# Reworked final projection and norm tail (last two output chunks together), plus start-up and layer-1 scheduling tweaks

A Trainium2 kernel in Tile, reviewed for correctness before it was run.

## The reference

~~~python
import jax
import jax.numpy as jnp
from jax import lax
import numpy as np
D_MODEL = 1024
BATCH = 1
SEQ = 512
DEPTH = 2
HEAD_DIM = 64
N_HEADS = D_MODEL // HEAD_DIM
SB_HEADS = N_HEADS // 2
NSA_HEADS = N_HEADS - SB_HEADS
NSA_KV_GROUPS = 2
FOX_HEADS = N_HEADS
CMP_LEN = 32
CMP_STRIDE = 16
SEL_LEN = 64
SEL_TOP = 16
WINDOW = 512
N_BRANCH = 3
Q_BLOCK = 128
ROPE_THETA = 500000.0
ROT_DIM = HEAD_DIM // 4
D_FF = 256 * ((8 * D_MODEL // 3 + 255) // 256)
CONV_WIDTH = 3
NORM_EPS = 1e-6
N_EVEN = (DEPTH + 1) // 2
N_ODD = DEPTH // 2
SB_W = SB_HEADS * HEAD_DIM
NSA_QW = NSA_HEADS * HEAD_DIM
NSA_KVW = NSA_KV_GROUPS * HEAD_DIM
EVEN_SPLITS = (SB_W, SB_W, SB_W, NSA_QW) + (NSA_KVW,) * 6 + (NSA_HEADS * N_BRANCH,)
EVEN_IN = sum(EVEN_SPLITS)
FOX_W = FOX_HEADS * HEAD_DIM
ODD_SPLITS = (FOX_W, FOX_W, FOX_W, FOX_HEADS)
ODD_IN = sum(ODD_SPLITS)
kernel_name = 'hybrid_stickbreak_nsa_fox_convffn'
def rmsnorm(x, g):
    x32 = x.astype(jnp.float32)
    y = x32 * lax.rsqrt(jnp.mean(x32 * x32, axis=-1, keepdims=True) + NORM_EPS)
    return y.astype(x.dtype) * g
def split_cols(h, sizes):
    offs = np.cumsum(sizes)[:-1].tolist()
    return jnp.split(h, offs, axis=-1)
def partial_rope(x, pos):
    half = ROT_DIM // 2
    inv_freq = ROPE_THETA ** (-(jnp.arange(half, dtype=jnp.float32) * 2.0 / ROT_DIM))
    ang = pos[:, None] * inv_freq[None, :]
    cos = jnp.cos(ang)[None, :, None, :].astype(x.dtype)
    sin = jnp.sin(ang)[None, :, None, :].astype(x.dtype)
    x1 = x[..., :half]
    x2 = x[..., half:ROT_DIM]
    return jnp.concatenate([x1 * cos - x2 * sin, x1 * sin + x2 * cos, x[..., ROT_DIM:]], axis=-1)
def masked_softmax(s, mask):
    s = jnp.where(mask, s, -jnp.inf)
    m = jnp.max(s, axis=-1, keepdims=True)
    m = jnp.where(jnp.isfinite(m), m, 0.0)
    e = jnp.where(mask, jnp.exp(s - m), 0.0)
    d = jnp.sum(e, axis=-1, keepdims=True)
    return e / jnp.where(d > 0, d, 1.0)
def sweep_query_blocks(fn, seq):
    out = lax.map(fn, jnp.arange(seq // Q_BLOCK))
    nb, bsz, q, nh, dh = out.shape
    return jnp.moveaxis(out, 0, 1).reshape(bsz, nb * q, nh, dh)
def stick_breaking_attention(q, k, v):
    bsz, seq, nh, dh = q.shape
    scale = dh ** -0.5
    kpos = jnp.arange(seq)
    def block(i):
        q0 = i * Q_BLOCK
        qb = lax.dynamic_slice_in_dim(q, q0, Q_BLOCK, axis=1)
        tpos = q0 + jnp.arange(Q_BLOCK)
        z = jnp.einsum('bqhd,bshd->bhqs', qb, k, preferred_element_type=jnp.float32) * scale
        mask = kpos[None, :] < tpos[:, None]
        log_keep = jnp.where(mask, jax.nn.log_sigmoid(-z), 0.0)
        after = lax.cumsum(log_keep, axis=3, reverse=True) - log_keep
        a = jnp.where(mask, jnp.exp(jax.nn.log_sigmoid(z) + after), 0.0)
        return jnp.einsum('bhqs,bshd->bqhd', a.astype(v.dtype), v)
    return sweep_query_blocks(block, seq)
def forgetting_attention(q, k, v, log_f):
    bsz, seq, nh, dh = q.shape
    scale = dh ** -0.5
    kpos = jnp.arange(seq)
    cum = jnp.transpose(jnp.cumsum(log_f, axis=1), (0, 2, 1))
    def block(i):
        q0 = i * Q_BLOCK
        qb = lax.dynamic_slice_in_dim(q, q0, Q_BLOCK, axis=1)
        cq = lax.dynamic_slice_in_dim(cum, q0, Q_BLOCK, axis=2)
        tpos = q0 + jnp.arange(Q_BLOCK)
        s = jnp.einsum('bqhd,bshd->bhqs', qb, k, preferred_element_type=jnp.float32) * scale
        s = s + (cq[..., :, None] - cum[..., None, :])
        p = masked_softmax(s, kpos[None, :] <= tpos[:, None])
        return jnp.einsum('bhqs,bshd->bqhd', p.astype(v.dtype), v)
    return sweep_query_blocks(block, seq)
def nsa_attention(q, k_cmp, v_cmp, k_slc, v_slc, k_win, v_win, gates, pos_k, pos_v, w_ck, w_cv):
    bsz, seq, nh, dh = q.shape
    ng = k_cmp.shape[2]
    rep = nh // ng
    scale = dh ** -0.5
    n_cmp = (seq - CMP_LEN) // CMP_STRIDE + 1
    c_start = jnp.arange(n_cmp) * CMP_STRIDE
    cidx = c_start[:, None] + jnp.arange(CMP_LEN)[None, :]
    def compress(t, pe, w):
        blocks = t[:, cidx] + pe[None, None, :, None, :]
        blocks = jnp.moveaxis(blocks, 3, 2).reshape(bsz, n_cmp, ng, CMP_LEN * dh)
        return blocks @ w
    cmp_end = c_start + CMP_LEN - 1
    kc = partial_rope(compress(k_cmp, pos_k, w_ck), cmp_end.astype(jnp.float32))
    vc = compress(v_cmp, pos_v, w_cv)
    n_sel = seq // SEL_LEN
    top = min(SEL_TOP, n_sel)
    ks = k_slc.reshape(bsz, n_sel, SEL_LEN, ng, dh).transpose(0, 3, 1, 2, 4)
    vs = v_slc.reshape(bsz, n_sel, SEL_LEN, ng, dh).transpose(0, 3, 1, 2, 4)
    sel_start = jnp.arange(n_sel) * SEL_LEN
    overlap = (c_start[:, None] < sel_start[None, :] + SEL_LEN) & (c_start[:, None] + CMP_LEN > sel_start[None, :])
    cmp_to_sel = overlap.astype(jnp.float32)
    blk = jnp.arange(n_sel)
    bi = jnp.arange(bsz)[:, None, None, None]
    gi = jnp.arange(ng)[None, :, None, None]
    kw = jnp.pad(k_win, ((0, 0), (WINDOW, 0), (0, 0), (0, 0)))
    vw = jnp.pad(v_win, ((0, 0), (WINDOW, 0), (0, 0), (0, 0)))
    def block(i):
        q0 = i * Q_BLOCK
        tpos = q0 + jnp.arange(Q_BLOCK)
        qb = lax.dynamic_slice_in_dim(q, q0, Q_BLOCK, axis=1).reshape(bsz, Q_BLOCK, ng, rep, dh)
        sc = jnp.einsum('bqgrd,bcgd->bgrqc', qb, kc, preferred_element_type=jnp.float32) * scale
        pc = masked_softmax(sc, cmp_end[None, :] <= tpos[:, None])
        o_cmp = jnp.einsum('bgrqc,bcgd->bqgrd', pc.astype(vc.dtype), vc)
        imp = jnp.einsum('bgrqc,cn->bgqn', pc, cmp_to_sel)
        cur = tpos // SEL_LEN
        causal = blk[None, :] <= cur[:, None]
        forced = (blk[None, :] == 0) | (blk[None, :] == cur[:, None]) | (blk[None, :] == cur[:, None] - 1)
        score = jnp.where(causal, jnp.where(forced, jnp.inf, imp), -jnp.inf)
        top_val, top_idx = lax.top_k(score, top)
        sel_ok = top_val > -jnp.inf
        kg = ks[bi, gi, top_idx]
        vg = vs[bi, gi, top_idx]
        kpos = top_idx[..., None] * SEL_LEN + jnp.arange(SEL_LEN)
        smask = sel_ok[..., None] & (kpos <= tpos[None, None, :, None, None])
        ss = jnp.einsum('bqgrd,bgqnld->bgrqnl', qb, kg, preferred_element_type=jnp.float32) * scale
        ps = masked_softmax(ss.reshape(bsz, ng, rep, Q_BLOCK, top * SEL_LEN),
                            smask.reshape(bsz, ng, 1, Q_BLOCK, top * SEL_LEN))
        ps = ps.reshape(bsz, ng, rep, Q_BLOCK, top, SEL_LEN)
        o_slc = jnp.einsum('bgrqnl,bgqnld->bqgrd', ps.astype(vg.dtype), vg)
        kwb = lax.dynamic_slice_in_dim(kw, q0, Q_BLOCK + WINDOW, axis=1)
        vwb = lax.dynamic_slice_in_dim(vw, q0, Q_BLOCK + WINDOW, axis=1)
        wpos = q0 - WINDOW + jnp.arange(Q_BLOCK + WINDOW)
        wmask = (wpos[None, :] >= 0) & (wpos[None, :] <= tpos[:, None]) & (wpos[None, :] > tpos[:, None] - WINDOW)
        sw = jnp.einsum('bqgrd,bkgd->bgrqk', qb, kwb, preferred_element_type=jnp.float32) * scale
        pw = masked_softmax(sw, wmask)
        o_win = jnp.einsum('bgrqk,bkgd->bqgrd', pw.astype(vwb.dtype), vwb)
        gb = lax.dynamic_slice_in_dim(gates, q0, Q_BLOCK, axis=1).reshape(bsz, Q_BLOCK, ng, rep, N_BRANCH)
        o = gb[..., 0:1] * o_cmp + gb[..., 1:2] * o_slc + gb[..., 2:3] * o_win
        return o.reshape(bsz, Q_BLOCK, nh, dh)
    return sweep_query_blocks(block, seq)
def even_mixer(h, w_in, pos_k, pos_v, w_ck, w_cv, w_out):
    bsz, seq, _ = h.shape
    sq, sk, sv, nq, kc, vc, ksl, vsl, kwn, vwn, g = split_cols(h @ w_in, EVEN_SPLITS)
    pos = jnp.arange(seq, dtype=jnp.float32)
    def heads(t):
        return t.reshape(bsz, seq, -1, HEAD_DIM)
    o_sb = stick_breaking_attention(heads(sq), heads(sk), heads(sv))
    o_nsa = nsa_attention(partial_rope(heads(nq), pos), heads(kc), heads(vc),
                          partial_rope(heads(ksl), pos), heads(vsl),
                          partial_rope(heads(kwn), pos), heads(vwn),
                          jax.nn.sigmoid(g.reshape(bsz, seq, NSA_HEADS, N_BRANCH)),
                          pos_k, pos_v, w_ck, w_cv)
    o = jnp.concatenate([o_sb.reshape(bsz, seq, SB_W), o_nsa.reshape(bsz, seq, NSA_QW)], axis=-1)
    return o @ w_out
def odd_mixer(h, w_in, b_f, w_out):
    bsz, seq, _ = h.shape
    q, k, v, f = split_cols(h @ w_in, ODD_SPLITS)
    log_f = jax.nn.log_sigmoid((f + b_f).astype(jnp.float32))
    o = forgetting_attention(q.reshape(bsz, seq, FOX_HEADS, HEAD_DIM),
                             k.reshape(bsz, seq, FOX_HEADS, HEAD_DIM),
                             v.reshape(bsz, seq, FOX_HEADS, HEAD_DIM), log_f)
    return o.reshape(bsz, seq, FOX_W) @ w_out
def conv_glu_ffn(h, w_in, conv_w, conv_b, w_out):
    a, b = jnp.split(h @ w_in, 2, axis=-1)
    taps = conv_w[:, None, :]
    a = lax.conv_general_dilated(a, taps, window_strides=(1,), padding=[(CONV_WIDTH - 1, 0)],
                                 dimension_numbers=('NWC', 'WIO', 'NWC'),
                                 feature_group_count=a.shape[-1]) + conv_b
    return (jax.nn.silu(a) * b) @ w_out
def setup_inputs(seed: int = 0) -> dict:
    key = jax.random.key(seed)
    k = jax.random.split(key, 17)
    def nrm(kk, shape, scale):
        return jax.random.normal(kk, shape, jnp.float32) * scale
    d = D_MODEL
    lc = CMP_LEN * HEAD_DIM
    return {
        'x': nrm(k[0], (BATCH, SEQ, d), 1.0),
        'attn_norm': 1.0 + nrm(k[1], (DEPTH, d), 0.02),
        'ffn_norm': 1.0 + nrm(k[2], (DEPTH, d), 0.02),
        'ev_w_in': nrm(k[3], (N_EVEN, d, EVEN_IN), d ** -0.5),
        'ev_cmp_pos_k': nrm(k[4], (N_EVEN, CMP_LEN, HEAD_DIM), 0.2),
        'ev_cmp_pos_v': nrm(k[5], (N_EVEN, CMP_LEN, HEAD_DIM), 0.2),
        'ev_cmp_w_k': nrm(k[6], (N_EVEN, lc, HEAD_DIM), lc ** -0.5),
        'ev_cmp_w_v': nrm(k[7], (N_EVEN, lc, HEAD_DIM), lc ** -0.5),
        'ev_w_out': nrm(k[8], (N_EVEN, SB_W + NSA_QW, d), (SB_W + NSA_QW) ** -0.5),
        'od_w_in': nrm(k[9], (N_ODD, d, ODD_IN), d ** -0.5),
        'od_b_f': 2.0 + nrm(k[10], (N_ODD, FOX_HEADS), 0.5),
        'od_w_out': nrm(k[11], (N_ODD, FOX_W, d), FOX_W ** -0.5),
        'ffn_w_in': nrm(k[12], (DEPTH, d, 2 * D_FF), d ** -0.5),
        'ffn_conv_w': nrm(k[13], (DEPTH, CONV_WIDTH, D_FF), CONV_WIDTH ** -0.5),
        'ffn_conv_b': nrm(k[14], (DEPTH, D_FF), 0.02),
        'ffn_w_out': nrm(k[15], (DEPTH, D_FF, d), D_FF ** -0.5),
        'final_norm': 1.0 + nrm(k[16], (d,), 0.02),
    }
def reference(x, attn_norm, ffn_norm, ev_w_in, ev_cmp_pos_k, ev_cmp_pos_v, ev_cmp_w_k, ev_cmp_w_v,
              ev_w_out, od_w_in, od_b_f, od_w_out, ffn_w_in, ffn_conv_w, ffn_conv_b, ffn_w_out,
              final_norm):
    for layer in range(DEPTH):
        h = rmsnorm(x, attn_norm[layer])
        if layer % 2 == 0:
            e = layer // 2
            x = x + even_mixer(h, ev_w_in[e], ev_cmp_pos_k[e], ev_cmp_pos_v[e],
                               ev_cmp_w_k[e], ev_cmp_w_v[e], ev_w_out[e])
        else:
            o = layer // 2
            x = x + odd_mixer(h, od_w_in[o], od_b_f[o], od_w_out[o])
        x = x + conv_glu_ffn(rmsnorm(x, ffn_norm[layer]), ffn_w_in[layer], ffn_conv_w[layer],
                             ffn_conv_b[layer], ffn_w_out[layer])
    return rmsnorm(x, final_norm)
_drawn_inputs = setup_inputs
def setup_inputs(seed=0):
    import zlib
    import numpy as np
    out = dict(_drawn_inputs(seed))
    spreads = {}
    factors = {'attn_norm': 3.165,
     'ffn_norm': 2.782,
     'ev_cmp_pos_k': 8.0,
     'ffn_conv_b': 4.187,
     'final_norm': 2.864}
    for name, (base, spread) in spreads.items():
        noise = np.random.default_rng([zlib.crc32(name.encode()), seed]).standard_normal(out[name].shape)
        drawn = base * np.exp(spread * noise) if base else spread * noise
        out[name] = jnp.asarray(drawn.astype(out[name].dtype))
    for name, factor in factors.items():
        out[name] = (out[name] * factor).astype(out[name].dtype)
    return out
~~~

## The kernel before

This version passed the check below.

Parts that the change does not touch are left out, as marked.

~~~python
from contextlib import ExitStack
import numpy as np
import concourse.bass as bass
import concourse.tile as tile
from concourse import mybir
from concourse._compat import with_exitstack
F32 = mybir.dt.float32
F32R = mybir.dt.float32r
BF = mybir.dt.bfloat16
AF = mybir.ActivationFunctionType
ALU = mybir.AluOpType
AX = mybir.AxisListType
PSUM = bass.MemoryType.PSUM
P = 128
SEQ = 512
D = 1024
NK = D // P
NF = 22
NB = SEQ // P
NEG = -1.0e30
EPS = 1e-6
POFF = ({0: 0, 1: 512, 3: 896, 2: 1024}, {2: 1280, 0: 1536, 1: 2048, 3: 2432})
TGRP = (((0, 0),), ((0, 1), (0, 3)), ((0, 2), (1, 2)), ((1, 0),), ((1, 1), (1, 3)))
EOFF = [0, 128, 384, 768]
NPERM = [0, 4, 1, 5, 2, 6, 3, 7]
class Fill:
    def __init__(self):
        self.q = []
    def add(self, *gens):
        self.q.extend([g, False] for g in gens)
    def _start(self, n):
        for it in self.q[:n]:
            if not it[1]:
# ... lines 34 to 51 left out
def pipeline(pairs, fill, steps):
    p1 = p2 = None
    for n, h in enumerate(list(pairs) + [None, None]):
# ... lines 55 to 67 left out
        if p1 is not None:
            seq.append(lambda: p1.T(2))
        if h is not None:
            seq.append(lambda: h.N(0))
        if p1 is not None:
            seq += [lambda: p1.T(3), lambda: p1.T(4)]
        f = steps(n)
        done = 0
        for m, a in enumerate(seq):
            a()
            want = f * (m + 1) // len(seq)
            fill.step(want - done)
            done = want
        p2, p1 = p1, h
@with_exitstack
def trunk(ctx, tc, A):
    nc = tc.nc
    pe, act, dve, pool, sp = nc.tensor, nc.scalar, nc.vector, nc.gpsimd, nc.sync
    EP = ctx.enter_context
    cp = EP(tc.tile_pool(name="cp", bufs=1))
    xp = EP(tc.tile_pool(name="xp", bufs=1))
    wp = EP(tc.tile_pool(name="wp", bufs=2))
    pp = EP(tc.tile_pool(name="pp", bufs=2, space=PSUM))
    def mm(out, l, r, st, sp_):
        pe.matmul(out, l, r, start=st, stop=sp_)
    def s_banks():
        return pp.tile([P, 2, SEQ], F32, tag="s", bufs=2, name="s")
    def s_bank():
        return s_banks()[:, 0]
    def table(last=None):
        if last is None:
            return act.preload_act_table_set("natural_log_exp_and_others").ins
        with tc.issue_after(last):
            return act.preload_act_table_set("natural_log_exp_and_others").ins
    silu = []
    X, XX = [], []
    def load_x(first=False):
        X.clear()
        XX.clear()
        for c in range(0, NK, 2):
            t = xp.tile([P, 2, SEQ], F32, tag=f"x{c // 2}", name=f"x{c // 2}")
            XX.append(t)
            for h in range(2):
                (act if first and c + h in (0, 2) else sp).dma_start(t[:, h], A["x"][c + h])
                X.append(t[:, h])
    def spare(n, shape, name, dt=F32):
        return xp.tile(shape, dt, tag=f"x{n}", name=name)
    XH = [xp.tile([P, SEQ], F32R, name=f"xh{c}") for c in range(NK)]
    XL = [xp.tile([P, SEQ], F32R, name=f"xl{c}") for c in range(NK)]
    ng = cp.tile([P, 5, NK], F32, name="ng")
    rstd = cp.tile([P, SEQ], F32, name="rstd")
    rtok = cp.tile([P, NB], F32, name="rtok")
    ident = cp.tile([P, P], F32, name="ident")
    maskb = cp.tile([P, 2, 2, P], BF, name="maskb")
    mk = cp.tile([P, SEQ], F32, name="mk")
    ones = cp.tile([P, P], F32, name="ones")
    conv = cp.tile([P, 2, NF, 4], F32, name="conv")
    mask32 = wp.tile([P, 2, 2, P], F32, tag="sq", bufs=2, name="mask32")
    def load_consts():
        for t, n in ((ones, "ones"), (ident, "ident"), (mask32, "mask2"), (mk, "mk"), (conv, "conv")):
            sp.dma_start(t, A[n])
        pool.tensor_copy(maskb, mask32)
    def warm():
        z = cp.tile([P, SEQ], BF, name="zero")
        pool.memset(z, 0.0)
        ps = pp.tile([P, SEQ], F32, tag="t", bufs=1, name="t")
        for n in range(8):
            mm(ps, z[:, 0:P], z, n == 0, n == 7)
    def weights(src, shape, alloc=None, pieces=1):
        w = wp.tile(shape, F32, tag="wraw", bufs=2, name="wraw")
        if pieces > 1:
            h = wp.tile(shape, F32R, tag="whi", bufs=2, name="whi")
            l = wp.tile(shape, F32R, tag="wlo", bufs=2, name="wlo")
            n = shape[1] // pieces
            for c in range(0, shape[1], n):
                sp.dma_start(w[:, c:c + n], src[:, c:c + n])
            return h, l, w
        sp.dma_start(w, src)
        if alloc is not None:
            h, l = alloc(shape)
        else:
            h = wp.tile(shape, F32R, tag="whi", bufs=2, name="whi")
            l = wp.tile(shape, F32R, tag="wlo", bufs=2, name="wlo")
# ... lines 151 to 153 left out
    def unit(src, use, ps=None, hl=None):
        h, l = weights(src, [P, NK, P]) if hl is None else hl
        yield
        ps = pp.tile([P, SEQ], F32, tag="mm", bufs=2, name="mm") if ps is None else ps()
        for k in range(NK):
            mm(ps, h[:, k], XH[k], k == 0, False)
            mm(ps, l[:, k], XH[k], False, False)
            mm(ps, h[:, k], XL[k], False, k == NK - 1)
            if k == NK - 1:
                use(ps)
            yield
    def vgroup(srcs, n, use, allocs=(None, None)):
        ws = [weights(s, [P, NK // 2, n], a) for s, a in zip(srcs, allocs)]
        yield
        for tb in range(NB):
            t = slice(tb * P, tb * P + P)
            ps = pp.tile([P, SEQ], F32, tag="mm", bufs=2, name="mm")
            for k in range(NK):
                h, l = ws[k // 4]
                o = ps[:, 0:n]
                mm(o, XH[k][:, t], h[:, k % 4], k == 0, False)
                mm(o, XH[k][:, t], l[:, k % 4], False, False)
                mm(o, XL[k][:, t], h[:, k % 4], False, k == NK - 1)
                if k == NK - 1:
                    use(tb, ps)
                if k % 2 == 1:
                    yield
    ACC = [None]
    def squares(c, eng=pool):
        sq = wp.tile([P, SEQ], F32, tag="sq", bufs=2, name="sq")
        act.activation(sq, X[c], AF.Square)
        if c == 0:
            ACC[0] = cp.tile([P, SEQ], F32, tag="acc", name="acc")
            eng.tensor_copy(ACC[0], sq)
        else:
            eng.tensor_add(ACC[0], ACC[0], sq)
    def feed(c, layer):
        scale_x(c, layer)
        squares(c)
    def scale_x(c, layer):
        g = ng[:, layer, c:c + 1]
        act.activation(XH[c], X[c], AF.Copy, scale=g)
        dve.scalar_tensor_tensor(XL[c], X[c], g, XH[c].bitcast(F32), op0=ALU.mult, op1=ALU.subtract)
    eps = cp.tile([P, 1], F32, name="eps")
    pool.memset(eps, EPS)
    def inv_sqrt(r, ss, n):
        t = wp.tile([P, SEQ], F32, tag="sq", bufs=2, name="rs_t")
        u = wp.tile([P, SEQ], F32, tag="sq", bufs=2, name="rs_u")
        t, u = t[:, :n], u[:, :n]
        dve.tensor_scalar(t, ss, 1.0 / D, EPS, op0=ALU.mult, op1=ALU.add)
        act.activation(u, ss, AF.Ln, bias=eps, scale=1.0 / D)
        act.activation(r, u, AF.Exp, scale=-0.5)
        dve.tensor_mul(u, r, r)
        dve.scalar_tensor_tensor(u, t, -0.5, u, op0=ALU.mult, op1=ALU.mult)
        dve.scalar_tensor_tensor(r, u, 1.5, r, op0=ALU.add, op1=ALU.mult)
    def finish(srcs, oh, ol):
        n = len(oh)
        m = NK - 1
        ws = [weights(src, [P, kn, P]) for src, kn in srcs]
        hw = [(h[:, k], l[:, k]) for (h, l), (_, kn) in zip(ws, srcs) for k in range(kn)]
        parts = (slice(0, 320), slice(320, SEQ))
        st = s_banks()
        pss, sqs = [], []
        def products(b, ks):
            t = parts[b]
            w = t.stop - t.start
            if b == len(pss):
                pss.append(pp.tile([P, SEQ], F32, tag="mm", bufs=2, name="mm"))
            ps = pss[b][:, 0:w]
            for k in ks:
                h, l = hw[k]
                mm(ps, h, oh[k][:, t], k == 0, False)
                mm(ps, l, oh[k][:, t], False, False)
                mm(ps, h, ol[k][:, t], False, k == n - 1)
        def square(b):
            t = parts[b]
            w = t.stop - t.start
            dve.tensor_add(X[m][:, t], X[m][:, t], pss[b][:, 0:w])
            sq = wp.tile([P, SEQ], F32, tag="sq2", bufs=2, name="sq")
            act.activation(sq[:, 0:w], X[m][:, t], AF.Square)
            sqs.append(sq[:, 0:w])
        def out(b):
            t = parts[b]
            w = t.stop - t.start
            inv_sqrt(rstd[:, t], st[:, b, 0:w], w)
            for c in (0, 2, 1, 4, 3, 6, 5):
                (pool if c in (1, 3, 5) else dve).tensor_mul(X[c][:, t], X[c][:, t], rstd[:, t])
            dve.scalar_tensor_tensor(X[m][:, t], X[m][:, t], ng[:, 4, m:m + 1], rstd[:, t], op0=ALU.mult, op1=ALU.mult)
            for c in range(0, NK, 2):
                (act if c in (0, 4) else sp).dma_start(A["out"][c:c + 2, :, t].rearrange("c p s -> p c s"), XX[c // 2][:, :, t])
        products(0, range(n))
        square(0)
        products(1, range(4))
        for b in range(2):
            mm(st[:, b, 0:parts[b].stop - parts[b].start], ones, ACC[0][:, parts[b]], True, False)
        mm(st[:, 0, 0:320], ones, sqs[0], False, True)
        products(1, range(4, n))
        out(0)
        square(1)
        mm(st[:, 1, 0:192], ones, sqs[1], False, True)
        out(1)
    def norm_stats(tok):
        st = s_banks()
        ps, ps2 = st[:, 0], st[:, 1]
        mm(ps, ones, ACC[0], True, True)
        inv_sqrt(rstd, ps, SEQ)
        if tok:
            for tb in range(NB):
                mm(ps2[:, tb:tb + 1], ACC[0][:, tb * P:tb * P + P], ones[:, 0:1], True, True)
            inv_sqrt(rtok, ps2[:, :NB], NB)
    def evac(qp, ps, scale, tag, bufs):
        f = qp.tile([P, SEQ], F32, tag=tag, bufs=bufs, name=tag)
        if scale == 1.0:
            dve.tensor_mul(f, ps, rstd)
        else:
            dve.scalar_tensor_tensor(f, ps, scale, rstd, op0=ALU.mult, op1=ALU.mult)
        return f
    def put_v(vt, h0, nh, tb, ps, c0):
        src = ps[:, c0:c0 + nh * 64].rearrange("p (h d) -> p h d", d=64)
        act.activation(vt[:, h0:h0 + nh, tb], src, AF.Copy, scale=rtok[:, tb:tb + 1])
    HALF = (slice(0, 64), slice(64, 128))
    class Pair:
        def __init__(self, ap, q, k, vt, vh, get_o, first, last, bias=None, gate=None, extra=None, done=None):
            self.__dict__.update(locals())
            self.started = False
        def start(self):
            if self.started:
                return
            self.started = True
            self.q, self.k = self.q(), self.k()
            if self.bias is not None:
                self.bias = self.bias()
            self.e = self.ap.tile([P, 2, 1280], F32, tag="e", bufs=2, name="e")
            self.nm = self.ap.tile([P, 2, NB], F32, tag="nm", bufs=2, name="nm")
            self.dn = self.ap.tile([P, 2, NB], F32, tag="dn", bufs=2, name="dn")
        def scores(self, ii, more):
            self.start()
            ps = s_banks()
            for i in ii:
# ... lines 293 to 295 left out
                for hd, r in enumerate(HALF):
                    mm(ps[:, hd, o:o + w], self.q[r, t], self.k[r, 0:w], True, more is None)
                if more is not None:
                    for hd, r in enumerate(HALF):
                        more(ps[:, hd, o:o + w], r, i)
            return ps
        def S(self, ii):
            ps = self.scores(ii, None)
            for i in reversed(ii):
                w = P * (i + 1)
                o = EOFF[i] - EOFF[ii[0]]
                for hd in range(2):
                    ei = self.e[:, hd, EOFF[i]:EOFF[i] + w]
                    nm, dn = self.nm[:, hd, i:i + 1], self.dn[:, hd, i:i + 1]
                    add = mk[:, 384 - P * i:512] if self.bias is None else self.bias[:, hd, EOFF[i]:EOFF[i] + w]
                    dve.tensor_tensor_reduce(ei, ps[:, hd, o:o + w], add, scale=-1.0, scalar=3.0e38,
                                             op0=ALU.add, op1=ALU.min, accum_out=nm)
                    act.activation(ei, ei, AF.Exp, bias=nm, scale=-1.0, accum_out=dn)
            if self.extra is not None and 0 in ii:
                self.extra.S()
        def N(self, b):
# ... lines 317 to 324 left out
        def T(self, n):
            if n == 0:
                self.ph = self.ap.tile([P, 2560], F32, tag="ph", bufs=1, name="ph")
            ps = pp.tile([P, SEQ], F32, tag="t", bufs=1, name="t")
# ... lines 329 to 345 left out
    class SbPair(Pair):
        def S(self, ii):
# ... lines 348 to 354 left out
            lt = self.ap.tile([P, 2, SEQ], F32, tag="lt", bufs=2, name="lt")
# ... lines 356 to 367 left out
        def N(self, b):
            pass
    def out_pair(of, oh, ol):
        act.copy(oh, of)
        dve.tensor_sub(ol, of, oh.bitcast(F32))
    def proj(m, srcs, oh, ol, use=None, ready=None):
# ... lines 374 to 378 left out
        ps = pp.tile([P, SEQ], F32, tag="mm", bufs=2, name="mm")
# ... lines 380 to 391 left out
    def layer0():
        with ExitStack() as es:
            qp = es.enter_context(tc.tile_pool(name="qp0", bufs=2))
            ap = es.enter_context(tc.tile_pool(name="ap0", bufs=2))
            c0 = es.enter_context(tc.tile_pool(name="c0", bufs=1))
            rc = c0.tile([P, SEQ], F32, tag="rc", name="rc")
            rs = c0.tile([P, SEQ], F32, tag="rs", name="rs")
            OH = [c0.tile([P, SEQ], F32R, name=f"oh{c}") for c in range(4)]
            OL = [c0.tile([P, SEQ], F32R, name=f"ol{c}") for c in range(4)]
            def o_tiles(c):
                if c >= 4 and c % 2 == 0:
                    t = ap.tile([P, 4, SEQ], F32R, tag="vtA" if c == 4 else "vtB", bufs=1, name=f"o{c}")
                    for d in range(2):
                        OH.append(t[:, d])
                        OL.append(t[:, 2 + d])
                return OH[c], OL[c]
            gates = c0.tile([P, NB, 24], F32, name="gates")
            gate = c0.tile([P, 3, 8, NB], F32, name="gate")
            Q, K, VT = {}, {}, {}
            def rope(f):
                s = ap.tile([P, SEQ], F32, tag="swp", bufs=1, name="swp")
                pool.memset(s, 0.0)
                for b in (0, 64):
                    sp.dma_start(s[b:b + 8], f[b + 8:b + 16])
                    sp.dma_start(s[b + 8:b + 16], f[b:b + 8])
                u = ap.tile([P, SEQ], F32, tag="rp", bufs=1, name="rp")
                dve.tensor_mul(u, s, rs)
                dve.tensor_mul(f, f, rc)
                dve.tensor_add(f, f, u)
            def q_use(key, rp):
                def use(ps):
                    f = evac(qp, ps, 0.125, "q", 3)
                    if rp:
                        rope(f)
                    Q[key] = f
                return use
            def k_use(key, rp):
                def use(ps):
                    f = evac(qp, ps, 1.0, "k", 3)
                    if rp:
                        rope(f)
                    K[key] = f
                return use
            def v_use(key, j):
                def use(tb, ps):
                    if tb == 0:
                        tag = "vn" if key == "n" else "vt" + "AB"[key]
                        VT["new"] = ap.tile([P, 4, NB, 64], F32, tag=tag, bufs=1, name="vt")
                    put_v(VT["new"], 0, 4, tb, ps, 0)
                    act.activation(gates[:, tb, 8 * j:8 * j + 8], ps[:, 256:264], AF.Exp, scale=nrt[:, tb:tb + 1])
                    if tb == NB - 1:
                        VT[key] = VT["new"]
                return use
            U = A["wu0"]
            v_own = (lambda sh: (ap.tile(sh, F32R, tag="vhi", bufs=1, name="vhi"), ap.tile(sh, F32R, tag="vlo", bufs=1, name="vlo")), None)
            v_sp = [lambda sh, n=n: (spare(2 * n, sh, "vhi", F32R), spare(2 * n + 1, sh, "vlo", F32R)) for n in range(2)]
            def wv(g):
                a = A[f"wv0_{g}"]
                return [a[0], a[1]]
            OF = {}
            def new_o():
                o = pp.tile([P, SEQ], F32, tag="o", bufs=1, name="o")
                return o
            def pair_done(c):
                def done(o):
                    out_pair(o, *o_tiles(c))
                    OF[c] = True
                return done
            nrt = c0.tile([P, NB], F32, name="nrt")
            cm = c0.tile([P, NB, 32], F32, name="cm")
            cv = c0.tile([P, NB], F32, name="cv")
            fl = Fill()
            h, l, w = weights(U[0], [P, NK, P], pieces=4)
            load_x(True)
            act.dma_start(ng, A["ng"])
            table()
            warm()
            for c in range(NK):
                if c % 2 == 0:
                    k = slice(c, c + 2)
                    act.copy(h[:, k], w[:, k])
                    dve.tensor_sub(l[:, k], w[:, k], h[:, k].bitcast(F32))
                scale_x(c, 0)
            early = []
            def early_bank():
                if not early:
                    early.append(s_banks())
                early.append(True)
                return early[0][:, len(early) - 2]
            fl.add(unit(U[0], q_use(0, False), hl=(h, l)), unit(U[4], k_use(0, False)),
                   unit(U[1], q_use(1, False), early_bank), unit(U[5], k_use(1, False), early_bank),
                   vgroup(wv(0), 264, v_use(0, 0), v_sp))
            fl._start(2)
            load_consts()
            for c in range(NK):
                squares(c, dve)
            fl.step(NK - 1)
            norm_stats(True)
            dve.tensor_scalar(nrt, rtok, -1.0, None, op0=ALU.mult)
            sp.dma_start(rc, A["ropec"])
            sp.dma_start(rs, A["ropes"])
            sp.dma_start(cm, A["cmask"])
            sp.dma_start(cv, A["cvalid"])
            fl.all()
            T2 = {}
            def c_use(key):
                def use(ps):
                    f = evac(qp, ps, 1.0, "k", 3)
                    t2 = spare(0 if key == "k" else 3, [P, 2, SEQ], "t2")
                    for g in range(2):
                        sp.dma_start(t2[0:64, g], f[g * 64:g * 64 + 64])
                        sp.dma_start(t2[64:128, g, 0:SEQ - 1], f[g * 64:g * 64 + 64, 1:SEQ])
                    pt = c0.tile([P, 16], F32, name="pos" + key)
                    sp.dma_start(pt, A["pos" + key])
                    wc = spare(1, [P, 16, 64], "wc")
                    sp.dma_start(wc, A["wc" + key])
                    gt = spare(2, [P, 16, 2, 31], "gt")
                    for g in range(2):
# ... lines 510 to 514 left out
                    T2[key] = (gt, wc)
                return use
            def compress(key):
                yield
                gt, wc = T2[key]
                ps2 = pp.tile([P, SEQ], F32, tag="mm", bufs=2, name="mm")
                for lp in range(16):
                    gg = gt[:, lp].rearrange("p g c -> p (g c)")
                    if key == "k":
                        mm(ps2[0:64, 0:62], wc[:, lp], gg, lp == 0, lp == 15)
                    else:
                        mm(ps2[0:62, 0:64], gg, wc[:, lp], lp == 0, lp == 15)
                if key == "k":
                    kc = c0.tile([64, 2, 31], F32, name="kc")
                    dve.tensor_copy(kc.rearrange("p g c -> p (g c)"), ps2[0:64, 0:62])
                    ks = c0.tile([64, 62], F32, name="ks")
                    pool.memset(ks, 0.0)
                    kcf = kc.rearrange("p g c -> p (g c)")
                    sp.dma_start(ks[0:8], kcf[8:16])
                    sp.dma_start(ks[8:16], kcf[0:8])
                    tab = c0.tile([64, 2, 62], F32, name="ctab")
                    sp.dma_start(tab, A["ctab"])
                    dve.tensor_mul(kcf, kcf, tab[:, 0])
                    dve.tensor_mul(ks, ks, tab[:, 1])
                    dve.tensor_add(kcf, kcf, ks)
                    bd = c0.tile([P, 2, 32], F32, name="bd")
                    pool.memset(bd, 0.0)
                    for g in range(2):
                        sp.dma_start(bd[g * 64:g * 64 + 64, g, 0:31], kc[:, g])
                    T2["bd"] = bd
                else:
                    vc = c0.tile([64, 2, 64], F32R, name="vc")
                    act.copy(vc[0:62, 0], ps2[0:62, 0:64])
                    dve.tensor_sub(vc[0:62, 1], ps2[0:62, 0:64], vc[0:62, 0].bitcast(F32))
                    vz = c0.tile([P, 2, P], F32R, name="vz")
                    pool.memset(vz.bitcast(F32), 0.0)
                    for g in range(2):
                        c = slice(64 * g, 64 * g + 64)
                        for r, b in ((g * 32, 0), (64 + g * 32, 0), (g * 32, 1)):
                            sp.dma_start(vz[r:r + 31, b, c].bitcast(F32), vc[g * 31:g * 31 + 31, b].bitcast(F32))
                    T2["vz"] = vz
                yield
# ... lines 557 to 562 left out
            class Cmp:
                def __init__(self, p):
                    self.p = p
                def S(self):
# ... lines 567 to 572 left out
                    s = ap.tile([P, NB, 2, 32], F32, tag="cs", bufs=1, name="cs")
                    m = ap.tile([P, NB, 2], F32, tag="cmx", bufs=1, name="cmx")
# ... lines 575 to 585 left out
                def T(self):
                    pt = pp.tile([P, SEQ], F32, tag="t", bufs=1, name="t")
                    for i in range(NB):
                        pe.transpose(pt[0:64, i * P:i * P + P], self.s[:, i].rearrange("p h c -> p (h c)"), ident)
                    pc = ap.tile([P, SEQ], F32R, tag="pc", bufs=1, name="pc")
# ... lines 591 to 593 left out
            def nsa_pairs(p):
# ... lines 595 to 603 left out
                for b, key in ((1, "s"), (2, "w")):
                    yield Pair(ap, lambda: fl.get(Q, ("n", p)), lambda key=key: fl.get(K, key), lambda: fl.get(VT, "n"),
                               2 * (b - 1), first_o if b == 1 else (lambda: box[0]), False, b == 2,
                               gate=gate[:, b, 2 * p:2 * p + 2], extra=cmp if b == 1 else None,
                               done=pair_done(4 + p) if b == 2 else None)
            qk = lambda p: (unit(U[p], q_use(p, False)), unit(U[4 + p], k_use(p, False)))
            fl.add(*qk(2), vgroup(wv(1), 264, v_use(1, 1), v_own), *qk(3),
                   unit(U[12], c_use("k")), unit(U[13], c_use("v")), unit(U[8], q_use(("n", 0), True)),
                   unit(U[14], k_use("s", True)), compress("k"), compress("v"),
                   unit(U[15], k_use("w", True)), vgroup(wv(2), 264, v_use("n", 2), v_own))
            pairs = [SbPair(ap, lambda p=p: fl.get(Q, p), lambda p=p: fl.get(K, p), lambda p=p: fl.get(VT, p // 2),
                            2 * (p % 2), new_o, True, True, done=pair_done(p)) for p in range(4)]
            pairs += [h for p in range(4) for h in nsa_pairs(p)]
            part = lambda m: proj(m, [(A["wo0"][m][:, 0:4], 4)], OH[:4], OL[:4], ready=lambda: 3 in OF)
            nq = lambda p: unit(U[8 + p], q_use(("n", p), True))
            def mid():
                make_gates()
                load_x()
                yield
                yield
            fl.add(nq(1), mid(), part(0), part(1), nq(2), part(2), part(3), nq(3), part(4), part(5), part(6), part(7))
            pipeline(pairs, fl, lambda n: 28 if n < 4 else 6)
            fl.all()
            fl.add(*[proj(m, [(A["wo0"][m][:, 4:8], 4)], OH[4:], OL[4:], lambda m: feed(m, 1)) for m in range(NK)])
            fl.all()
    layer0()
    def ffn(layer, nl, final):
        with ExitStack() as es:
            fp = es.enter_context(tc.tile_pool(name=f"fp{layer}", bufs=2))
            fl = Fill()
            for half in range(2):
                GH, GL = [], []
                def pair(c):
                    cw = conv[:, layer, c]
                    box = []
                    def use_a(ps):
                        a = fp.tile([P, SEQ], F32, tag="a", bufs=2, name="a")
                        t = fp.tile([P, SEQ], F32, tag="tt", bufs=2, name="tt")
                        box.append(t)
                        dve.tensor_mul(a, ps, rstd)
                        act.activation(t, a, AF.Identity, bias=cw[:, 3:4], scale=cw[:, 2:3])
                        dve.scalar_tensor_tensor(t[:, 2:], a[:, :SEQ - 2], cw[:, 0:1], t[:, 2:], op0=ALU.mult, op1=ALU.add)
                        dve.scalar_tensor_tensor(t[:, 1:], a[:, :SEQ - 1], cw[:, 1:2], t[:, 1:], op0=ALU.mult, op1=ALU.add)
                        silu.append(act.activation(t, t, AF.Silu).ins)
                    def use_b(ps):
                        b = fp.tile([P, SEQ], F32, tag="b", bufs=2, name="b")
                        dve.tensor_mul(b, ps, rstd)
                        dve.tensor_mul(b, b, box[0])
                        gh = fp.tile([P, SEQ], F32R, tag="gh", bufs=14, name="gh")
                        gl = fp.tile([P, SEQ], F32R, tag="gl", bufs=14, name="gl")
                        act.copy(gh, b)
                        dve.tensor_sub(gl, b, gh.bitcast(F32))
                        GH.append(gh)
                        GL.append(gl)
                    return unit(A["wfi"][layer, 2 * c], use_a), unit(A["wfi"][layer, 2 * c + 1], use_b)
                for c in range(11 * half, 11 * half + 11):
                    fl.add(*pair(c))
                if not half:
                    fl.step(NK - 1)
                    norm_stats(False)
                fl.all()
                if half:
                    table(silu[-1])
                src = lambda m: [(A["wfo6"][layer, m, half], 6), (A["wfo5"][layer, m, half], 5)]
                use = (final if final else lambda m: feed(m, nl)) if half else None
                if half and final:
                    fl.add(*[proj(m, src(m), GH, GL, use) for m in range(NK - 1)])
                    fl.all()
                    finish(src(NK - 1), GH, GL)
                    return
                fl.add(*[proj(m, src(m), GH, GL, use) for m in range(NK)])
                fl.all()
    ffn(0, 2, None)
    def layer1():
        with ExitStack() as es:
            qp = es.enter_context(tc.tile_pool(name="qp1", bufs=2))
            ap = es.enter_context(tc.tile_pool(name="ap1", bufs=2))
            c1 = es.enter_context(tc.tile_pool(name="c1", bufs=1))
            OH = [c1.tile([P, SEQ], F32R, name=f"oh{c}") for c in range(NK - 1)]
            OL = [c1.tile([P, SEQ], F32R, name=f"ol{c}") for c in range(NK - 1)]
            def o_tiles(c):
                if c == NK - 1:
                    OH.append(c1.tile([P, SEQ], F32R, tag="lf", name="oh7"))
                    OL.append(c1.tile([P, SEQ], F32R, tag="uo", name="ol7"))
                return OH[c], OL[c]
            bf = c1.tile([P, 16], F32, name="bf")
            sp.dma_start(bf, A["bf"])
            dp = es.enter_context(tc.tile_pool(name="dp", bufs=1, space=bass.MemoryType.DRAM))
            cd = dp.tile([16, SEQ], F32, name="cd")
            lf = c1.tile([P, NB, 16], F32, tag="lf", name="lf")
            uo = c1.tile([P, SEQ], F32, tag="uo", name="uo")
            sp.dma_start(uo, A["uo"])
            Q, K, VT = {}, {}, {}
            U = A["wu1"]
            def q_use(key):
                def use(ps):
                    Q[key] = evac(qp, ps, 0.125, "q", 3)
                return use
            def k_use(key):
                def use(ps):
                    K[key] = evac(qp, ps, 1.0, "k", 3)
                return use
            def v_use(g):
                def use(tb, ps):
                    if tb == 0:
                        VT["new"] = ap.tile([P, 4, NB, 64], F32, tag="vt", bufs=2, name="vt")
# ... lines 710 to 712 left out
                    if g == 0:
                        y = c1.tile([P, 16], F32, name="fy")
                        ab = c1.tile([P, 16], F32, name="fab")
                        dve.scalar_tensor_tensor(y, ps[:, 256:272], rtok[:, tb:tb + 1], bf, op0=ALU.mult, op1=ALU.add)
                        act.activation(ab, y, AF.Abs)
                        act.activation(ab, ab, AF.Exp, scale=-1.0)
                        act.activation(ab, ab, AF.Ln, bias=1.0)
                        dve.tensor_scalar(y, y, 0.0, None, op0=ALU.min)
                        dve.tensor_sub(lf[:, tb], y, ab)
                    put_v(vt, 0, 4, tb, ps, 0)
                return use
            def wv(g):
                a = A[f"wv1_{g}"]
                return [a[0], a[1]]
            def cums():
                ps = s_bank()
                for tb in range(NB):
                    mm(ps[0:16, tb * P:SEQ], lf[:, tb], uo[:, 0:SEQ - tb * P], tb == 0, tb == NB - 1)
                cs = wp.tile([16, SEQ], F32, tag="sq", bufs=2, name="csum")
                act.activation(cs, ps[0:16], AF.Copy, scale=-1.0)
                sp.dma_start(cd, cs)
            CB = {}
            def gates(p):
                cb = ap.tile([P, 2, 1280], F32, tag="cb", bufs=2, name="cb")
                for i in reversed(range(NB)):
                    w = P * (i + 1)
                    sp.dma_start(cb[:, :, EOFF[i]:EOFF[i] + w],
                                 cd[2 * p:2 * p + 2, 0:w].unsqueeze(0).to_broadcast([P, 2, w]))
                    d = cb[:, :, EOFF[i] + w - P:EOFF[i] + w]
                    pool.tensor_tensor(d, d, mk[:, 384:512].unsqueeze(1).to_broadcast([P, 2, P]), op=ALU.add)
                CB[p] = cb
            fl = Fill()
            v_l1 = lambda sh: tuple(ap.tile([P, NK // 2, 272], F32R, tag=t, bufs=1, name=t)[:, :, 0:sh[2]] for t in ("vhi", "vlo"))
            fl.add(unit(U[0], q_use(0)), vgroup(wv(0), 272, v_use(0), (v_l1, None)), unit(U[8], k_use(0)),
                   unit(U[1], q_use(1)), unit(U[9], k_use(1)))
            fl.step(NK - 1)
            norm_stats(True)
            fl.get(VT, 0)
            fl.step(2)
            cums()
            gates(0)
            fl.all()
            OF = {}
            def new_o():
                o = pp.tile([P, SEQ], F32, tag="o", bufs=1, name="o")
                return o
            def pair_done(c):
                def done(o):
                    out_pair(o, *o_tiles(c))
                    OF[c] = True
                return done
            part = lambda m: proj(m, [(A["wo1"][m][:, 0:4], 4)], OH[:4], OL[:4], ready=lambda: 3 in OF)
            qk = lambda p: (unit(U[p], q_use(p)), unit(U[8 + p], k_use(p)))
            vg = lambda g: vgroup(wv(g), 256, v_use(g), (v_l1, None))
            fl.add(*qk(2), vg(1), *qk(3), *qk(4), vg(2), *qk(5), *qk(6), vg(3), *qk(7))
            fl.add(*[part(m) for m in range(NK)])
            pairs = [Pair(ap, lambda p=p: fl.get(Q, p), lambda p=p: fl.get(K, p), lambda p=p: fl.get(VT, p // 2),
                          2 * (p % 2), new_o, True, True, bias=lambda p=p: bias(p), done=pair_done(p)) for p in range(8)]
            def bias(p):
                if p < 7:
# ... lines 773 to 775 left out
            fl.all()
            fl.add(*[proj(m, [(A["wo1"][m][:, 4:8], 4)], OH[4:], OL[4:], lambda m: feed(m, 3)) for m in range(NK)])
            fl.all()
    layer1()
    def last(m):
        squares(m)
        act.activation(X[m], X[m], AF.Copy, scale=ng[:, 4, m:m + 1])
    ffn(1, 4, last)
def _units(w):
# ... lines 785 to 789 left out
def _consts():
    f = np.float32
    inv = (f(500000.0) ** (-(np.arange(8, dtype=f) * f(2.0) / f(16)))).astype(f)
    def rope(pos):
        ang = (pos.astype(f)[:, None] * inv[None, :]).astype(f)
        c, s = np.cos(ang).astype(f), np.sin(ang).astype(f)
        C = np.ones((64, len(pos)), f)
        S = np.zeros((64, len(pos)), f)
# ... lines 798 to 800 left out
    C, S = rope(np.arange(SEQ))
    c2, s2 = rope(np.arange(31) * 16 + 31)
    q = np.arange(P)
    tok = np.arange(SEQ).reshape(NB, P).T
    end = np.append(np.arange(31) * 16 + 31, 10 ** 6)
    cmask = np.where(end[None, None, :] <= tok[:, :, None], 0.0, NEG).astype(f)
    tri = np.where(q[None, :] < q[:, None], 0.0, NEG).astype(f)
# ... lines 808 to 853 left out
def kernel(**inputs):
# ... lines 855 to 858 left out
    A = {n: nc.dram_tensor(n, a.shape, mybir.dt.from_np(a.dtype), kind="ExternalInput").ap() for n, a in arrays.items()}
    A["out"] = nc.dram_tensor("out", (NK, P, SEQ), F32, kind="ExternalOutput").ap()
# ... lines 861 to 865 left out
~~~

## The change

The change shortens the serial tail of the last FFN. The last two output chunks now go through `finish` together: both chunks for the first 320 tokens, then both for the remaining 192, so the norm statistics of the first part are computed while the tensor engine still multiplies. The last squares and the second statistics run at high priority, and all scaling and output DMAs follow. Smaller edits lengthen the warm-up, issue the `ng` load earlier, start a third weight load before the first norm, and put layer 1's first query accumulation in an "s" bank.

~~~diff
--- before.py
+++ after.py
@@ -130,10 +130,10 @@
     def warm():
         z = cp.tile([P, SEQ], BF, name="zero")
         pool.memset(z, 0.0)
         ps = pp.tile([P, SEQ], F32, tag="t", bufs=1, name="t")
-        for n in range(8):
-            mm(ps, z[:, 0:P], z, n == 0, n == 7)
+        for n in range(12):
+            mm(ps, z[:, 0:P], z, n == 0, n == 11)
     def weights(src, shape, alloc=None, pieces=1):
         w = wp.tile(shape, F32, tag="wraw", bufs=2, name="wraw")
         if pieces > 1:
             h = wp.tile(shape, F32R, tag="whi", bufs=2, name="whi")
@@ -205,54 +205,63 @@
         act.activation(r, u, AF.Exp, scale=-0.5)
         dve.tensor_mul(u, r, r)
         dve.scalar_tensor_tensor(u, t, -0.5, u, op0=ALU.mult, op1=ALU.mult)
         dve.scalar_tensor_tensor(r, u, 1.5, r, op0=ALU.add, op1=ALU.mult)
-    def finish(srcs, oh, ol):
+    def finish(src, oh, ol):
         n = len(oh)
-        m = NK - 1
-        ws = [weights(src, [P, kn, P]) for src, kn in srcs]
-        hw = [(h[:, k], l[:, k]) for (h, l), (_, kn) in zip(ws, srcs) for k in range(kn)]
+        ms = (NK - 2, NK - 1)
+        hw = {}
+        for m in ms:
+            ws = [(weights(a, [P, kn, P]), kn) for a, kn in src(m)]
+            hw[m] = [(h[:, k], l[:, k]) for (h, l), kn in ws for k in range(kn)]
         parts = (slice(0, 320), slice(320, SEQ))
+        width = (320, 192)
         st = s_banks()
-        pss, sqs = [], []
-        def products(b, ks):
+        def products(m, b, ps, ks):
+            for k in ks:
+                h, l = hw[m][k]
+                o, t = ps[:, 0:width[b]], parts[b]
+                mm(o, h, oh[k][:, t], k == 0, False)
+                mm(o, l, oh[k][:, t], False, False)
+                mm(o, h, ol[k][:, t], False, k == n - 1)
+        def square(m, b, ps):
+            t, w = parts[b], width[b]
+            dve.tensor_add(X[m][:, t], X[m][:, t], ps[:, 0:w])
+            sq = wp.tile([P, SEQ], F32, tag="sq2", bufs=4, name="sq")
+            act.activation(sq[:, 0:w], X[m][:, t], AF.Square)
+            return sq[:, 0:w]
+        def scale(b, cs):
             t = parts[b]
-            w = t.stop - t.start
-            if b == len(pss):
-                pss.append(pp.tile([P, SEQ], F32, tag="mm", bufs=2, name="mm"))
-            ps = pss[b][:, 0:w]
-            for k in ks:
-                h, l = hw[k]
-                mm(ps, h, oh[k][:, t], k == 0, False)
-                mm(ps, l, oh[k][:, t], False, False)
-                mm(ps, h, ol[k][:, t], False, k == n - 1)
-        def square(b):
-            t = parts[b]
-            w = t.stop - t.start
-            dve.tensor_add(X[m][:, t], X[m][:, t], pss[b][:, 0:w])
-            sq = wp.tile([P, SEQ], F32, tag="sq2", bufs=2, name="sq")
-            act.activation(sq[:, 0:w], X[m][:, t], AF.Square)
-            sqs.append(sq[:, 0:w])
-        def out(b):
-            t = parts[b]
-            w = t.stop - t.start
-            inv_sqrt(rstd[:, t], st[:, b, 0:w], w)
-            for c in (0, 2, 1, 4, 3, 6, 5):
-                (pool if c in (1, 3, 5) else dve).tensor_mul(X[c][:, t], X[c][:, t], rstd[:, t])
-            dve.scalar_tensor_tensor(X[m][:, t], X[m][:, t], ng[:, 4, m:m + 1], rstd[:, t], op0=ALU.mult, op1=ALU.mult)
-            for c in range(0, NK, 2):
-                (act if c in (0, 4) else sp).dma_start(A["out"][c:c + 2, :, t].rearrange("c p s -> p c s"), XX[c // 2][:, :, t])
-        products(0, range(n))
-        square(0)
-        products(1, range(4))
+            for c in cs:
+                if c in ms:
+                    dve.scalar_tensor_tensor(X[c][:, t], X[c][:, t], ng[:, 4, c:c + 1], rstd[:, t], op0=ALU.mult, op1=ALU.mult)
+                else:
+                    dve.tensor_mul(X[c][:, t], X[c][:, t], rstd[:, t])
+                if c % 2 == 1:
+                    (act if c in (1, 5) else sp).dma_start(A["out"][c - 1:c + 1, :, t].rearrange("c p s -> p c s"), XX[c // 2][:, :, t])
+        sqs = {}
         for b in range(2):
-            mm(st[:, b, 0:parts[b].stop - parts[b].start], ones, ACC[0][:, parts[b]], True, False)
-        mm(st[:, 0, 0:320], ones, sqs[0], False, True)
-        products(1, range(4, n))
-        out(0)
-        square(1)
-        mm(st[:, 1, 0:192], ones, sqs[1], False, True)
-        out(1)
+            for m in ms:
+                ps = pp.tile([P, SEQ], F32, tag="mm", bufs=2, name="mm")
+                products(m, b, ps, range(n))
+                if b == 1 and m == ms[1]:
+                    with tc.high_priority():
+                        sqs[m, b] = square(m, b, ps)
+                else:
+                    sqs[m, b] = square(m, b, ps)
+                if b == 0 and m == ms[0]:
+                    for b2 in range(2):
+                        mm(st[:, b2, 0:width[b2]], ones, ACC[0][:, parts[b2]], True, False)
+                if b == 1 and m == ms[0]:
+                    for m2 in ms:
+                        mm(st[:, 0, 0:320], ones, sqs[m2, 0], False, m2 == ms[1])
+                    inv_sqrt(rstd[:, parts[0]], st[:, 0, 0:320], 320)
+        with tc.high_priority():
+            for m2 in ms:
+                mm(st[:, 1, 0:192], ones, sqs[m2, 1], False, m2 == ms[1])
+            inv_sqrt(rstd[:, parts[1]], st[:, 1, 0:192], 192)
+        scale(0, range(NK))
+        scale(1, range(NK))
     def norm_stats(tok):
         st = s_banks()
         ps, ps2 = st[:, 0], st[:, 1]
         mm(ps, ones, ACC[0], True, True)
@@ -461,10 +470,10 @@
             cm = c0.tile([P, NB, 32], F32, name="cm")
             cv = c0.tile([P, NB], F32, name="cv")
             fl = Fill()
             h, l, w = weights(U[0], [P, NK, P], pieces=4)
+            act.dma_start(ng, A["ng"])
             load_x(True)
-            act.dma_start(ng, A["ng"])
             table()
             warm()
             for c in range(NK):
                 if c % 2 == 0:
@@ -485,8 +494,9 @@
             load_consts()
             for c in range(NK):
                 squares(c, dve)
             fl.step(NK - 1)
+            fl._start(3)
             norm_stats(True)
             dve.tensor_scalar(nrt, rtok, -1.0, None, op0=ALU.mult)
             sp.dma_start(rc, A["ropec"])
             sp.dma_start(rs, A["ropes"])
@@ -666,11 +676,11 @@
                     table(silu[-1])
                 src = lambda m: [(A["wfo6"][layer, m, half], 6), (A["wfo5"][layer, m, half], 5)]
                 use = (final if final else lambda m: feed(m, nl)) if half else None
                 if half and final:
-                    fl.add(*[proj(m, src(m), GH, GL, use) for m in range(NK - 1)])
+                    fl.add(*[proj(m, src(m), GH, GL, use) for m in range(NK - 2)])
                     fl.all()
-                    finish(src(NK - 1), GH, GL)
+                    finish(src, GH, GL)
                     return
                 fl.add(*[proj(m, src(m), GH, GL, use) for m in range(NK)])
                 fl.all()
     ffn(0, 2, None)
@@ -742,9 +752,9 @@
                     pool.tensor_tensor(d, d, mk[:, 384:512].unsqueeze(1).to_broadcast([P, 2, P]), op=ALU.add)
                 CB[p] = cb
             fl = Fill()
             v_l1 = lambda sh: tuple(ap.tile([P, NK // 2, 272], F32R, tag=t, bufs=1, name=t)[:, :, 0:sh[2]] for t in ("vhi", "vlo"))
-            fl.add(unit(U[0], q_use(0)), vgroup(wv(0), 272, v_use(0), (v_l1, None)), unit(U[8], k_use(0)),
+            fl.add(unit(U[0], q_use(0), s_bank), vgroup(wv(0), 272, v_use(0), (v_l1, None)), unit(U[8], k_use(0)),
                    unit(U[1], q_use(1)), unit(U[9], k_use(1)))
             fl.step(NK - 1)
             norm_stats(True)
             fl.get(VT, 0)
~~~

## The check

The check is the build for the chip, then a run in the instruction-level simulator with its race detector on. The run must end, and the outputs must be finite and agree with the reference within bounds. The ways it can end:

A. it passes
B. a data race: two accesses to the same memory (SBUF, PSUM or DRAM) that nothing orders, a PSUM bank conflict among them
C. a semaphore race: a wait that different increments can meet, or an increment or clear that is not ordered with a wait and can change what the wait sees
D. deadlock or hang: instructions wait on each other for ever, whether the build finds the cycle, the simulator stops, or the run times out
E. NaN or inf turns up in an output or on the way
F. wrong values: finite, but they differ from the reference by more than the check allows
G. a read of memory that was never written or still holds another tile's data, or an access out of bounds
H. the build refuses the kernel: no space, an operand or instruction that the hardware rules do not allow, or a check of the builder such as low-precision accumulation
I. the chip stops the program with an error

## The review, before the run

**Weight slots in `finish` (least trusted).** The loop `for m in ms: ws = [(weights(a, [P, kn, P]), kn) for a, kn in src(m)]` makes four weight loads: a 6-block and a 5-block for chunk 6, then the same for chunk 7. With no `alloc` and `pieces=1`, `weights` takes `tag="whi", bufs=2` and `tag="wlo", bufs=2`. The diff leaves those counts at two. The old `finish` held exactly two pairs; this one holds four.

The use order is `for b in range(2): for m in ms`, so products run (6,0), (7,0), (6,1), (7,1). Chunk 6's pairs fill both slots and are last read by products(6,1). The third `whi`, chunk 7's first, can be written only after every reader of chunk 6's first `whi` is done, and products(6,1) is among them.

Products(6,1) could escape only by running before products(7,0). Its accumulator is `pp.tile(..., tag="mm", bufs=2)`, and tiles of one tag are first written in code order: ps(6,0), ps(7,0), ps(6,1), ps(7,1). The first write of ps(7,0) is `mm(o, h, oh[k][:, t], k == 0, False)` with chunk 7's `h`.

The cycle is therefore:
- chunk 7's `whi` waits for the release of chunk 6's `whi`;
- that release waits for products(6,1);
- products(6,1) waits for ps(7,0) to be first written;
- ps(7,0) waits for chunk 7's `whi`.

`wlo` has the same cycle. `tc.high_priority()` covers only the last square and the second statistics, and priority does not create slots. `wraw` is safe, since it is read only while the split is made. The scheduler should find no runnable instruction at build time.

**Other parts of `finish`.**
- `sq2` has four buffers for four squares, all live until the statistics matmuls. That is enough.
- `st` puts the two parts in separate banks. Each opens with `True, False` on ACC and closes on chunk 7's square. By the Trainium skill's PSUM page, a first matmul clears the bits of its own bank only, so the open groups do not disturb each other.
- ACC now holds chunks 0 to 5, because `proj` runs over `range(NK - 2)`. Squares 6 and 7 are added separately, so each chunk counts once.
- `last` applies the final gain to chunks 0 to 5, and `scale` applies `ng[:, 4]` to chunks 6 and 7. No gain is missed or doubled.
- Each output DMA follows the scaling of both members of its pair, and Tile orders it on those writes.

**SBUF.** Two more `sq2` buffers cost 4 KiB per partition. A count of the visible layer-1 tiles gives about 207 KiB with them, against about 208 KiB usable. This is tight, and the omitted lines could matter.

**Start-up.** `fl._start(3)` issues the `U[1]` weights before the last matmul of `U[0]`. The new `whi` waits for that matmul, which needs only XH and XL, so there is no cycle. `_start` stops at the first yield, so no PSUM slot is taken early. Moving the `ng` DMA changes only issue order.

**Warm-up.** Twelve zero matmuls, with `n == 0` and `n == 11` as flags, form a sound group.

**Layer 1.** `unit(U[0], q_use(0), s_bank)` takes one "s" slot and `norm_stats` the other. `cums` takes a third tile only after `fl.get(VT, 0)` has run past `U[0]`'s evacuation in code. That evacuation needs `rstd`, which `norm_stats` supplies independently. No cycle.

**Numerics and races.** Products, split terms and norm formula are unchanged. Tile generates the semaphores, and no manual synchronisation is added.

Chances: A 6%, B 1%, C 1%, D 84%, E 1%, F 1%, G 1%, H 5%, I 0%.

Forecast: D

## The result

The version deadlocked.

~~~text
DeadlockException: Deadlock detected!
Tile whi_9864 (needed by I-9866, InstTensorCopy from kernel.py::151) is waiting for a slot of tag 'whi' (without tag= or offset=, a tile's tag is its name) of pool 'wp' (bufs=2); all of that tag's slots are held by whi_9852, whi_9858.
If the tiles on a line above must be live at the same time, raise bufs= for their tag or give some of them another tag.
  line 871, in kernel: with tile.TileContext(nc) as tc:
~~~

## The repair

A later version passed the same check. Against the failing version:

~~~diff
--- before.py
+++ after.py
@@ -200,24 +200,25 @@
         t = wp.tile([P, SEQ], F32, tag="sq", bufs=2, name="rs_t")
         u = wp.tile([P, SEQ], F32, tag="sq", bufs=2, name="rs_u")
         t, u = t[:, :n], u[:, :n]
         dve.tensor_scalar(t, ss, 1.0 / D, EPS, op0=ALU.mult, op1=ALU.add)
         act.activation(u, ss, AF.Ln, bias=eps, scale=1.0 / D)
         act.activation(r, u, AF.Exp, scale=-0.5)
         dve.tensor_mul(u, r, r)
         dve.scalar_tensor_tensor(u, t, -0.5, u, op0=ALU.mult, op1=ALU.mult)
         dve.scalar_tensor_tensor(r, u, 1.5, r, op0=ALU.add, op1=ALU.mult)
-    def finish(src, oh, ol):
+    def finish(fp, src, oh, ol):
         n = len(oh)
         ms = (NK - 2, NK - 1)
         hw = {}
         for m in ms:
-            ws = [(weights(a, [P, kn, P]), kn) for a, kn in src(m)]
+            own = lambda sh: tuple(fp.tile(sh, F32R, tag=f"{t}{sh[1]}", bufs=1, name=t) for t in ("fh", "fl"))
+            ws = [(weights(a, [P, kn, P], own if m == ms[0] else None), kn) for a, kn in src(m)]
             hw[m] = [(h[:, k], l[:, k]) for (h, l), kn in ws for k in range(kn)]
         parts = (slice(0, 320), slice(320, SEQ))
         width = (320, 192)
         st = s_banks()
         def products(m, b, ps, ks):
             for k in ks:
                 h, l = hw[m][k]
                 o, t = ps[:, 0:width[b]], parts[b]
                 mm(o, h, oh[k][:, t], k == 0, False)
@@ -673,19 +674,19 @@
                     norm_stats(False)
                 fl.all()
                 if half:
                     table(silu[-1])
                 src = lambda m: [(A["wfo6"][layer, m, half], 6), (A["wfo5"][layer, m, half], 5)]
                 use = (final if final else lambda m: feed(m, nl)) if half else None
                 if half and final:
                     fl.add(*[proj(m, src(m), GH, GL, use) for m in range(NK - 2)])
                     fl.all()
-                    finish(src, GH, GL)
+                    finish(fp, src, GH, GL)
                     return
                 fl.add(*[proj(m, src(m), GH, GL, use) for m in range(NK)])
                 fl.all()
     ffn(0, 2, None)
     def layer1():
         with ExitStack() as es:
             qp = es.enter_context(tc.tile_pool(name="qp1", bufs=2))
             ap = es.enter_context(tc.tile_pool(name="ap1", bufs=2))
             c1 = es.enter_context(tc.tile_pool(name="c1", bufs=1))
~~~

## Which parts matter

Each of these was run through the same check:

- the repair without its part at lines 214 to 214 (from `ws = [(weights(a, [P, kn, P]), kn) for a, kn in src(m)]`) of the failing version: deadlocked, as before

## Why

**The fault.** `finish` keeps four pairs of split weights live in a pool that has two slots for each of their tags. The loads are made by

`ws = [(weights(a, [P, kn, P]), kn) for a, kn in src(m)]`

inside `for m in ms:`, and `src(m)` gives two blocks. That is four calls. Without `alloc` and `pieces`, each call takes `h` with `tag="whi", bufs=2` and `l` with `tag="wlo", bufs=2`. The old `finish` held one chunk, which is two pairs, and fitted exactly.

**Code order.** The `whi` tiles appear in this order: chunk 6's 6-block, chunk 6's 5-block, chunk 7's 6-block, chunk 7's 5-block. After them `for b in range(2): for m in ms` gives products(6,0), products(7,0), products(6,1), products(7,1). The first two `whi` tiles are read by products(6,0) and again by products(6,1). The third is read by products(7,0), which stands between those two.

**Who waits for whom.** The third `whi` needs a slot at its first write. Both slots are held by chunk 6's tiles until products(6,1) has read them. Products(6,1) writes its own `mm` tile. Tiles of one tag are first written in code order, so it must follow the first write of the `mm` tile of products(7,0). That first write is a matmul that takes chunk 7's `h`, which is the waiter. The cycle is closed.

**The message.** It names one waiter and two holders of tag `whi`, pool `wp`, `bufs=2`. Counting calls in `finish`, the third is the first that needs back a slot taken in `finish` itself, and chunk 6's two tiles are the holders. The tile numbers 9852, 9858 and 9864 are evenly spaced, which fits three consecutive `weights` calls. The split instructions, including the one at `kernel.py::151`, are left out, so their exact form is not shown.

**The repair.** For chunk 6 the call becomes `weights(a, [P, kn, P], own if m == ms[0] else None)`. `own` allocates from `fp` with tags `fh6`, `fl6`, `fh5`, `fl5`, one buffer each. Chunk 6 no longer occupies `whi` or `wlo`, and chunk 7's two pairs fit the two slots. Each tile that must be live then has a slot, so this cures the cycle rather than hiding it. It costs (6 + 5) × 128 × 4 × 2 = 11,264 bytes per partition in `fp`.

The run without the part at line 214 deadlocked as before, so that part is needed. The other two parts, `def finish(fp, src, oh, ol):` and `finish(fp, src, GH, GL)`, only bring `fp` into reach. That run kept them, so they cure nothing alone.

**Not involved.** The repaired version passed with the twelve warm-up matmuls, the moved `ng` load, `fl._start(3)`, the `s_bank` for `U[0]` in layer 1, `sq2` with four buffers and the `high_priority` blocks all in place.

**Not settled.** The tool names only `whi`. Whether `wlo` alone would block is not shown: the first write of the `mm` tile of products(7,0) takes `h` and not `l`, so the cycle through that first write does not carry over to `wlo`. Raising `bufs` for `whi` and `wlo` to four, or running both parts of chunk 6 before chunk 7, would also break the cycle; neither was run. The first might not fit in SBUF, and the second shortens the intended overlap, since fewer products are left after the first part's last square.

## On a chip

The build stopped in the scheduler, so no program reached a chip. The Trainium skill's page on debugging hangs lists an unsatisfiable set of dependencies or semaphore waits as a usual cause of a kernel-level hang, and the same two slots and order written with hand-placed semaphores would be such a set; this is inferred, and no run shows it.

## The review in hindsight

The review was right, and its account matches the message: tag `whi`, two slots, a third tile waiting. The deciding step was to count four `weights` calls against `bufs=2` and then ask whether chunk 6's tiles could be released early. "Products(6,1) could escape only by running before products(7,0)" is the question that matters, and the order of first writes under tag `mm` closed it. A count of slots alone would have shown pressure, not a cycle.

One weak step is the SBUF line. It gives "about 207 KiB" without showing the sum, although further tiles may stand in lines left out. The repaired version keeps `sq2` at four buffers and passed, so space was not the obstacle there. Another is "`wlo` has the same cycle": the first write of the accumulator of products(7,0) takes `h` alone, so the argument given for `whi` does not by itself cover `wlo`.

## What to carry to other kernels

When a loop is widened to keep several items' operands alive, count the tiles of each tag between the first load and the last read, and compare with `bufs`. If there are more tiles than slots, look at the order of use: an order that returns to the first item after the second needs both items' tiles at once. Include the order forced by other tags, such as the PSUM accumulators, before supposing that the scheduler can reorder its way out. Giving the first item's set its own tags removed the cycle here, without raising the shared count.
